# A change to a kernel

A Trainium2 kernel in Tile for eight cores. Each change is traced through the code before it is run; then its result is given, and at the end why.

## The inputs

From the reference program:

~~~python
D_MODEL = 1024
BATCH = 1
SEQ = 256
DEPTH = 2
CTX_LEN = 256
GRID_W = 64
HEAD_DIM = 64
N_MOD = 9
D_FF = 2816
EPS = 1e-6
NEG_INF = -1e30
NA_HEADS = 4
NA_WIN_H_MAX = 8
NA_WIN_W = 16
NA_QCB = 16
NA_KCB = 32
NA_WIDTH = NA_HEADS * HEAD_DIM
POOL_WINDOWS = (2, 4, 8, 16)
POOL_GROUPS = 4
POOL_WIDTH = 256
POOL_GC = POOL_WIDTH // POOL_GROUPS
GQA_Q_HEADS = 8
GQA_KV_HEADS = 2
GQA_GROUP = GQA_Q_HEADS // GQA_KV_HEADS
GQA_QB = 128
GQA_Q_WIDTH = GQA_Q_HEADS * HEAD_DIM
GQA_KV_WIDTH = GQA_KV_HEADS * HEAD_DIM
ROPE_THETA = 10000.0
OFF_A_Q = 0
OFF_A_K = OFF_A_Q + NA_WIDTH
OFF_A_V = OFF_A_K + NA_WIDTH
OFF_B_U = OFF_A_V + NA_WIDTH
OFF_C_Q = OFF_B_U + POOL_WIDTH
OFF_C_K = OFF_C_Q + GQA_Q_WIDTH
OFF_C_V = OFF_C_K + GQA_KV_WIDTH
D_IN = OFF_C_V + GQA_KV_WIDTH
D_MIX = NA_WIDTH + POOL_WIDTH + GQA_Q_WIDTH
kernel_name = 'hybrid_na_pool_gqa_macaron_dit'
_drawn_inputs = setup_float32
def setup_float32(seed: int = 0) -> dict:
    key = jax.random.key(0)
    ks = jax.random.split(key, 20)
    nrm = jax.random.normal
    f32 = jnp.float32
    return {
        'x': nrm(ks[0], (BATCH, SEQ, D_MODEL), f32),
        'c': nrm(ks[1], (BATCH, D_MODEL), f32),
        'ctx': nrm(ks[2], (BATCH, CTX_LEN, D_MODEL), f32),
        'c_ctx': nrm(ks[3], (D_MODEL,), f32),
        'w_ada': nrm(ks[4], (DEPTH, D_MODEL, N_MOD * D_MODEL), f32) * D_MODEL ** -0.5,
        'b_ada': nrm(ks[5], (DEPTH, N_MOD * D_MODEL), f32) * 0.02,
        'norm_g': 1.0 + 0.05 * nrm(ks[6], (DEPTH, 3, D_MODEL), f32),
        'ffn1_up': nrm(ks[7], (DEPTH, D_MODEL, 2 * D_FF), f32) * D_MODEL ** -0.5,
        'ffn1_down': nrm(ks[8], (DEPTH, D_FF, D_MODEL), f32) * D_FF ** -0.5,
        'ffn2_up': nrm(ks[9], (DEPTH, D_MODEL, 2 * D_FF), f32) * D_MODEL ** -0.5,
        'ffn2_down': nrm(ks[10], (DEPTH, D_FF, D_MODEL), f32) * D_FF ** -0.5,
        'w_in': nrm(ks[11], (DEPTH, D_MODEL, D_IN), f32) * D_MODEL ** -0.5,
        'w_out': nrm(ks[12], (DEPTH, D_MIX, D_MODEL), f32) * D_MIX ** -0.5,
        'na_rpb': nrm(ks[13], (DEPTH, NA_HEADS, 2 * NA_WIN_H_MAX - 1, 2 * NA_WIN_W - 1), f32) * 0.1,
        'pool_w': nrm(ks[14], (DEPTH, POOL_GROUPS, POOL_GC, POOL_GC), f32) * POOL_GC ** -0.5,
        'pool_scale': 1.0 + 0.1 * nrm(ks[15], (DEPTH, POOL_WIDTH), f32),
        'q_norm_g': 1.0 + 0.05 * nrm(ks[16], (DEPTH, HEAD_DIM), f32),
        'k_norm_g': 1.0 + 0.05 * nrm(ks[17], (DEPTH, HEAD_DIM), f32),
        'final_g': 1.0 + 0.05 * nrm(ks[18], (D_MODEL,), f32),
    }
def setup_float32(seed=0):
    import zlib
    import numpy as np
    out = dict(_drawn_inputs(seed))
    spreads = {}
    factors = {'na_rpb': 8.0, 'q_norm_g': 8.0, 'k_norm_g': 8.0}
    for name, (base, spread) in spreads.items():
        noise = np.random.default_rng([zlib.crc32(name.encode()), seed]).standard_normal(out[name].shape)
        drawn = base * np.exp(spread * noise) if base else spread * noise
        out[name] = __import__('jax').numpy.asarray(drawn.astype(out[name].dtype))
    for name, factor in factors.items():
        out[name] = (out[name] * factor).astype(out[name].dtype)
    return out
def setup_inputs():
    return {k: jnp.asarray(v).astype(jnp.bfloat16) for k, v in setup_float32(0).items()}
~~~

## The kernel

This version passes the check below. Parts that the changes do not touch are left out, as marked.

~~~python
import numpy as np
import concourse.bass as bass
from concourse import mybir
BF = mybir.dt.bfloat16
F32 = mybir.dt.float32
FH = mybir.dt.float16
ALU = mybir.AluOpType
ACTF = mybir.ActivationFunctionType
AXX = mybir.AxisListType.X
AX8 = ("core_a", "core_b", "hbm")
AX4 = ("core_a", "core_b")
GROUPS = [list(range(8))]
EPS = 1e-6
def input_shard_spec():
    return {
        "c": (None, AX8),
        "c_ctx": (AX8,),
        "w_ada": (None, AX8, None),
        "ffn1_down": (None, AX8, None),
        "ffn2_down": (None, AX8, None),
        "w_in": (None, AX8, None),
        "w_out": (None, None, AX8),
# ... lines 23 to 27 left out
def _bf16(a):
    import ml_dtypes
    return np.ascontiguousarray(a, dtype=np.float32).astype(ml_dtypes.bfloat16)
def _tables():
# ... lines 32 to 46 left out
    m = np.tile(m[None, :, None, :], (2, 1, 4, 1)).reshape(128, 256)
# ... lines 48 to 57 left out
    for r in range(8):
# ... lines 59 to 62 left out
        M = np.zeros((n, n), np.float32)
# ... lines 64 to 70 left out
def kernel(tc, ins, outs):
    nc = tc.nc
    out = outs[0]
    T = _tables()
# ... lines 75 to 78 left out
    wk = es.enter_context(tc.sbuf_pool(name="wk", bufs=2))
    pp = es.enter_context(tc.psum_pool(name="pp", bufs=2))
    def ps(tag="ms", dt=F32):
        return pp.tile([128, 512] if dt == F32 else [128, 1024], dt, name=tag, tag=tag, bufs={"up": 4, "dn": 2, "ms": 2}[tag])
    V, S, G, PE, SY = nc.vector, nc.scalar, nc.gpsimd, nc.tensor, nc.sync
# ... lines 84 to 97 left out
    for l in range(2):
        for i in range(3):
            for s in (0, 1):
# ... lines 101 to 106 left out
                hg[l, i, s] = cp.tile([128, 8, 258], FH, name=f"hg{l}{i}{s}")
                st[l, i, s] = cp.tile([128, 256], BF, name=f"st{l}{i}{s}")
        for i in (0, 2):
            for s in (0, 1):
# ... lines 111 to 115 left out
                ar[l, i, s] = cp.tile([128, 8, 256], FH, name=f"ar{l}{i}{s}")
        for s in (0, 1):
# ... lines 118 to 122 left out
            oa[l, s] = cp.tile([128, 8, 256], FH, name=f"oa{l}{s}")
    mr = [cp.tile([128, 8, n], F32, name=f"mr{j}") for j, n in enumerate((32, 6, 8, 18))]
    sh = [cp.tile([128, 8, 2], FH, name=f"sh{l}") for l in range(2)]
    wi = [cp.tile([128, 8, 448], BF, name=f"wi{l}") for l in range(2)]
    fo = ar[0, 0, 1]
    fs = cp.tile([128, 2, 8], F32, name="fs")
# ... lines 129 to 133 left out
    def bcast(dst, src, **kw):
        s_ = next(semi)
        inc = cc.remote_dma_broadcast_einops(dst, src, remote_sem=s_, **kw)
        cc.wait_inc(s_, inc, acquire=[dst])
# ... lines 138 to 140 left out
    WINDOW = 7000
    DEP = mybir.DependencyInfo(mybir.DependencyClass.Sync, mybir.DependencyReason.DATA)
    def mm(*a, **kw):
        st_["pe"] = PE.matmul(*a, **kw)
    def wl1(out_, in_, mark):
# ... lines 146 to 150 left out
        if mark is not None:
            tc.add_manual_dep(i_.ins, mark.ins.name, DEP, reason="pace")
            if n < 600:
                return
            if len(paced) >= 4:
                tc.add_manual_dep(i_.ins, paced[-4][0].ins.name, DEP, reason="pace")
# ... lines 157 to 159 left out
        for prev, m in reversed(paced):
            a += m
            if a > WINDOW:
                tc.add_manual_dep(i_.ins, prev.ins.name, DEP, reason="pace")
                break
        paced.append((i_, n))
    def warm(n):
        p_ = ps()
        for _ in range(n):
            mm(p_[:, 0:400], lhsT=cb[:, 0:128], rhs=cb[:, 0:400], start=True, stop=True)
    def wl(out_, in_):
        if st_["now"]:
            wl1(out_, in_, None)
        else:
            lq.append((out_, in_))
    def tick(n=1):
        ptick(2)
        if st_["now"]:
            return
        while n > 0 and lq:
            o_, i_ = lq.pop(0)
            if callable(o_):
                o_()
                continue
            wl1(o_, i_, st_["pe"])
            n -= 1 if o_.shape[0] * o_.shape[-1] > 128 * 256 else 0.34
    pq = []
    def ptick(n=1):
        while n > 0 and pq:
            pq.pop(0)()
            n -= 1
    def later(f):
        lq.append((f, None))
    def flush():
        while lq:
            tick(1)
    mhalf = cp.tile([128, 1], F32, name="mhalf")
    V.memset(mhalf[:], -0.5)
    tl = wk.tile([128, 1], F32, name="tl", bufs=1)
    S.activation(out=tl[:], in_=mhalf[:], func=ACTF.Tanh)
    cb = cp.tile([128, 656], BF, name="cb")
    SY.dma_start(out=cb[:, 0:400], in_=cb_d[:, 0:400])
    xf = {}
    def load_xf(s, f):
        xf[s] = wk.tile([128, 2, 1024], BF, name=f"xf{s}", tag="arsend", bufs=2)
        for a in range(2):
            f(out=xf[s][:, a, :], in_=ins["ctx" if s else "x"][0, a * 128:a * 128 + 128, :])
    load_xf(1, SY.dma_start)
    crow = cp.tile([128, 2], BF, name="crow")
    SY.dma_start(out=crow[:, 0:1], in_=ins["c"][0].unsqueeze(1))
    SY.dma_start(out=crow[:, 1:2], in_=ins["c_ctx"][:].unsqueeze(1))
    wada = [wp.tile([128, 9216], BF, name=f"wada{l}", tag="wada", bufs=1) for l in range(2)]
    SY.dma_start(out=wada[0][:, 0:2048], in_=ins["w_ada"][0, :, 0:2048])
    eye, anti, ones, sel, msk = cb[:, 0:128], cb[:, 128:256], cb[:, 256:384], cb[:, 384:400], cb[:, 400:656]
    ch = cp.tile([128, 256], FH, name="ch")
    eyeh, onesh = ch[:, 0:128], ch[:, 128:256]
    brow = cp.tile([128, 2, 128], BF, name="brow")
    V.memset(brow[:], 0.0)
    grow = cp.tile([128, 128], BF, name="grow")
    V.memset(grow[:], 0.0)
    grow2 = cp.tile([128, 128], BF, name="grow2")
# ... lines 221 to 225 left out
    def load_xin(s):
        xin[s] = wk.tile([128, 2, 128], BF, name=f"xin{s}", tag="qkn", bufs=2)
        wl(xin[s][:], ins["ctx" if s else "x"][0][:, bass.ds(pid * 128, 128)].rearrange("(a p) f -> p a f", p=128))
    V.tensor_copy(eyeh, eye)
    V.tensor_copy(onesh, ones)
    up, dn, wo, wraw = {}, {}, {}, {}
    def load_up(l, i):
        t = wp.tile([128, 8, 704], BF, name=f"up{l}{i}", tag="up", bufs=2)
        src = ins["ffn1_up" if i == 0 else "ffn2_up"]
        for b, k in [(b, k) for b in (0, 1) for k in (0, 2, 4, 6)] if (l, i) == (0, 0) else [(b, k) for k in (0, 2, 4, 6) for b in (0, 1)]:
            if (l, i, b, k) == (0, 0, 1, 0):
                load_xf(0, lambda out, in_: wl(out, in_))
            wl(t[:, k:k + 2, b * 352:b * 352 + 352],
               src[l, k * 128:k * 128 + 256, bass.ds(pid * 352 + b * 2816, 352)].rearrange("(k p) f -> p k f", p=128))
        up[l, i] = t
    def load_dn(l, i):
        t = wp.tile([128, 3, 1024], BF, name=f"dn{l}{i}", tag="dn", bufs=2)
        src = ins["ffn1_down" if i == 0 else "ffn2_down"]
        for j in range(2):
            wl(t[:, j, :], src[l, j * 128:j * 128 + 128, :])
        wl(t[0:96, 2, :], src[l, 256:352, :])
        dn[l, i] = t
    def load_win(l):
        wraw[l] = wk.tile([128, 1792], BF, name="wraw", tag="wraw", bufs=1)
        wl(wraw[l][:, 0:1024], ins["w_in"][l, :, 0:1024])
        wl(wraw[l][:, 1024:1792], ins["w_in"][l, :, 1024:1792])
    def load_ada(l, a, b, n):
        w = (b - a) // n
        for q in range(n):
            wl(wada[l][:, a + q * w:a + q * w + w], ins["w_ada"][l, :, a + q * w:a + q * w + w])
    def stage_win(l):
        w = wraw[l]
        sg = wk.tile([128, 8, 448], BF, name="wsg", tag="wsg", bufs=1)
# ... lines 259 to 270 left out
    def send_win(l, sg):
        ptick(99)
        bcast(wi[l][:], sg[:], rearrange="R p S f -> S p R f")
    def load_wo(l):
        t = wp.tile([128, 8, 2, 128], BF, name=f"wo{l}", tag="wo", bufs=2)
        src = ins["w_out"]
        for x_ in range(2):
            wl(t[0:64, :, x_, :], src[l, 512:1024, :].rearrange("(r p) d -> p r d", p=64))
        t2 = t[64:128].rearrange("p (g h) x d -> p g h x d", h=2)
        oas = src[l, 0:256, :].rearrange("(g p) d -> p g d", p=64)
        obs = src[l, 256:512, :].rearrange("(g p) d -> p g d", p=64)
        for h_ in range(2):
            wl(t2[:, :, h_, h_, :], oas)
            wl(t2[:, :, h_, 1 - h_, :], obs)
        wo[l] = t
    C, X = 1, 0
    th = wk.tile([128, 2], F32, name="cth")
    S.activation(out=th[:], in_=crow[:], func=ACTF.Tanh, scale=0.5)
    sc2 = cp.tile([128, 2], F32, name="sc2")
    V.scalar_tensor_tensor(out=sc2[:], in0=th[:], scalar=1.0, in1=crow[:], op0=ALU.add, op1=ALU.mult)
    scb = cp.tile([128, 2], FH, name="scb")
    V.tensor_scalar(out=scb[:], in0=sc2[:], scalar1=0.5, scalar2=None, op0=ALU.mult)
    mod = [cp.tile([128, 9, 2], F32, name=f"mod{l}") for l in range(2)]
    gs = [cp.tile([128, 3, 2], F32, name=f"gs{l}") for l in range(2)]
    ggs = {}
    gT = cp.tile([128, 16], F32, name="gT")
    bT = [cp.tile([128, 72], F32, name=f"bT{l}") for l in range(2)]
    h = [cp.tile([128, 256], F32, name=f"h{s}") for s in range(2)]
    ssend = {}
    HALF = ((1, 1, 0), (1, 2, 0))
    for l in range(2):
        for i in range(3):
            for s in range(2):
                if (l, i, s) in hg and (l, i) != (0, 0):
                    ssend[l, i, s] = cp.tile([128, 258], FH, name=f"ss{l}{i}{s}")
                    z_ = 129 if (l, i, s) in HALF else 257
                    V.memset(ssend[l, i, s][:, z_:z_ + 1], 0.0)
    e2 = cp.tile([2, 2, 128], BF, name="e2")
    V.tensor_copy(e2[:], cb[0:2, 0:2].unsqueeze(2).to_broadcast([2, 2, 128]))
    def prep_b(l):
        p_ = ps(dt=BF)
        PE.transpose(p_[:, 0:128], brow[:, l, :], eye)
        V.tensor_copy(bT[l][:], p_[:, 0:72])
    gF = cp.tile([128, 8], F32, name="gF")
    def prep_g():
        p_ = ps(dt=BF)
        PE.transpose(p_[:, 0:128], grow[:], eye)
        V.tensor_copy(gT[:, 0:6], p_[:, 0:6])
        V.tensor_copy(gF[:], p_[:, 8:16])
    ms0, xT = {}, {}
    def x_sq(s):
        m_ = wk.tile([128, 2], F32, name="xms", bufs=2)
        for a in range(2):
            S.activation(out=wada[0][:, s * 1024:s * 1024 + 1024], in_=xf[s][:, a, :], func=ACTF.Square, accum_out=m_[:, a:a + 1])
        ms0[s] = m_
    def x_rstd(s):
        ms = wk.tile([128, 2], F32, name="ms", bufs=2)
        V.tensor_scalar(out=ms[:], in0=ms0[s][:], scalar1=1.0 / 1024, scalar2=EPS, op0=ALU.mult, op1=ALU.add)
        rc = wk.tile([128, 2], F32, name="rc", bufs=2)
        G.tensor_tensor(out=rc[:], in0=ms[:], in1=mhalf[:].to_broadcast([128, 2]), op=ALU.pow)
        rcs[0, 0, s] = (rc, None)
    def x_T(s):
        xT[s] = [ps("dn", BF), ps("dn", BF)]
        for k in range(8):
            for a in range(2):
                PE.transpose(xT[s][k // 4][:, (k % 4) * 256 + a * 128:(k % 4) * 256 + a * 128 + 128], xf[s][:, a, k * 128:k * 128 + 128], eye)
    mF = cp.tile([128, 8, 2, 2], F32, name="mF")
    gsF = cp.tile([128, 8, 2], F32, name="gsF")
    def x_mods():
        V.tensor_reduce(out=mF[:].rearrange("p j m s -> p (j m s)"), in_=mr[0][:].rearrange("p r f -> p f r"), axis=AXX, op=ALU.add)
        V.scalar_tensor_tensor(out=gsF[:], in0=mF[:, :, 1, :], scalar=1.0, in1=gF[:].unsqueeze(2).to_broadcast([128, 8, 2]), op0=ALU.add, op1=ALU.mult)
    def x_G(s, vs):
        for k in range(8):
            o_, i_ = hg[0, 0, s][:, k, 0:256], xT[s][k // 4][:, (k % 4) * 256:(k % 4) * 256 + 256]
            if k in vs:
                V.tensor_scalar(out=o_, in0=i_, scalar1=gsF[:, k, s:s + 1], scalar2=None, op0=ALU.mult)
            else:
                S.activation(out=o_, in_=i_, func=ACTF.Copy, scale=gsF[:, k, s:s + 1])
        G.tensor_copy(hg[0, 0, s][:, :, 256:257], mF[:, :, 0, s:s + 1])
    def prep_vecs2():
        p_ = ps(dt=BF)
        PE.transpose(p_[:, 0:128], grow2[:], eye)
        V.tensor_copy(gT[:, 6:10], p_[:, 6:10])
    def prep_x(s):
        p_ = ps(dt=BF)
        for a in range(2):
            PE.transpose(p_[:, a * 128:a * 128 + 128], xin[s][:, a, :], eye)
        S.copy(h[s][:], p_[:, 0:256])
    def mods(l, m0, m1, dst):
        n = m1 - m0
        p_ = ps("up")
# ... lines 362 to 366 left out
        snd = wk.tile([128, 8, n * 2], F32, name=f"msnd_{n}", bufs=1)
# ... lines 368 to 375 left out
    def mods_in(l, m0, m1, dst):
        V.tensor_reduce(out=mod[l][:, m0:m1, :].rearrange("p m s -> p (m s)"), in_=dst[:].rearrange("p r f -> p f r"), axis=AXX, op=ALU.add)
    def mod_vecs(l, i0, i1):
        n = i1 - i0
        V.scalar_tensor_tensor(out=gs[l][:, i0:i1, :], in0=mod[l][:].rearrange("p (i m) s -> p i m s", m=3)[:, i0:i1, 1, :], scalar=1.0,
                               in1=gT[:, l * 3 + i0:l * 3 + i1].unsqueeze(2).to_broadcast([128, n, 2]), op0=ALU.add, op1=ALU.mult)
        for i in range(i0, i1):
            for s in range(2):
                if (l, i, s) in ssend:
                    z_ = 128 if (l, i, s) in HALF else 256
                    G.tensor_copy(ssend[l, i, s][:, z_:z_ + 1], mod[l][:, 3 * i, s:s + 1])
    def gate(l, m):
        G.tensor_scalar(out=mod[l][:, m, :], in0=mod[l][:, m, :], scalar1=0.25, scalar2=None, op0=ALU.mult)
    nxt = lambda l, i: (l, i + 1) if i < 2 else (l + 1, 0)
    def pre_h(l, i, s):
        l2, i2 = nxt(l, i)
        gg = cp.tile([128, 1], F32, name=f"gg{l}{i}{s}")
        g2 = gs[l2][:, i2, s:s + 1] if l2 < 2 else gT[:, 6:7]
        G.tensor_tensor(out=gg[:], in0=mod[l][:, 3 * i + 2, s:s + 1], in1=g2, op=ALU.mult)
        hG = wk.tile([128, 256], F32, name=f"hG{s}", bufs=1)
        V.tensor_scalar(out=hG[:], in0=h[s][:], scalar1=g2, scalar2=None, op0=ALU.mult)
        ggs[l, i, s] = (gg, hG)
    sqs = {}
    def stats_sq(l, i, s):
        sqs[l, i, s] = wk.tile([128, 256], BF, name="sq")
        S.activation(out=sqs[l, i, s][:], in_=h[s][:], func=ACTF.Square)
    def STAT(l, i, s):
        sq = sqs[l, i, s]
        p_ = ps()
        mm(p_[0:16, 0:256], lhsT=sel, rhs=sq[:], start=True, stop=True)
        ss_ = wk.tile([16, 256], BF, name="stsend", bufs=3)
        S.copy(ss_[:], p_[0:16, 0:256])
        bcast(st[l, i, s][:], ss_[:], repeat="R p f -> S (R p) f")
    def upd_h(l, i, s, p_):
        l2, i2 = nxt(l, i)
        gg, hG = ggs[l, i, s]
        if l2 < 2:
            sd = ssend[l2, i2, s]
            V.scalar_tensor_tensor(out=sd[:, 0:256], in0=p_[:, 0:256], scalar=gg[:], in1=hG[:], op0=ALU.mult, op1=ALU.add)
            bcast(hg[l2, i2, s][:], sd[:], repeat="R p f -> S p R f")
        V.scalar_tensor_tensor(out=h[s][:], in0=p_[:, 0:256], scalar=mod[l][:, 3 * i + 2, s:s + 1], in1=h[s][:], op0=ALU.mult, op1=ALU.add)
        if l2 < 2:
            stats_sq(l2, i2, s)
    def first_h(s):
        sd = ssend[0, 0, s]
        V.tensor_scalar(out=sd[:, 0:256], in0=h[s][:], scalar1=gs[0][:, 0, s:s + 1], scalar2=None, op0=ALU.mult)
        bcast(hg[0, 0, s][:], sd[:], repeat="R p f -> S p R f")
    rcs, Rs = {}, {}
    def rstd_col(l, i, s):
        pc = ps()
        for t in range(2):
            mm(pc[:, t:t + 1], lhsT=st[l, i, s][:, t * 128:t * 128 + 128], rhs=ones[:, 0:1], start=True, stop=True)
        ms = wk.tile([128, 2], F32, name="ms", bufs=2)
        V.tensor_scalar(out=ms[:], in0=pc[:, 0:2], scalar1=1.0 / 1024, scalar2=EPS, op0=ALU.mult, op1=ALU.add)
        rc = wk.tile([128, 2], F32, name="rc", bufs=2)
        G.tensor_tensor(out=rc[:], in0=ms[:], in1=mhalf[:].to_broadcast([128, 2]), op=ALU.pow)
        rcs[l, i, s] = (rc, None)
    def rstd_dg(l, i, s):
        rc = rcs[l, i, s][0]
        dg = wk.tile([128, 2, 128], FH, name="dg", bufs=2)
        for t in range(2):
            V.tensor_scalar(out=dg[:, t, :], in0=eyeh, scalar1=rc[:, t:t + 1], scalar2=None, op0=ALU.mult)
        rcs[l, i, s] = (rc, dg)
    def rstd_row(l, i, s):
        rc, dg = rcs[l, i, s]
        p_ = ps()
        mm(p_[:, 0:256], lhsT=onesh, rhs=dg[:].rearrange("p t c -> p (t c)"), start=True, stop=True)
        R = wk.tile([128, 256], F32, name="Rt", bufs=2)
        S.copy(R[:], p_[:, 0:256])
        Rs[l, i, s] = R
    hids, upst, dnst = {}, {}, {}
    def U(l, i, s, t, part):
        w = 128 if t < 2 else 96
        x_ = hg[l, i, s]
        W = up[l, i]
        if t == 0 and part == 0:
            hids[l, i, s] = wk.tile([128, 3, 256], FH, name="hid", bufs=2)
        p_ = ps("up")
        off = 352 * part + t * 128
        for k in range(8):
            mm(p_[0:w, 0:257], lhsT=W[:, k, off:off + w], rhs=x_[:, k, 0:257], start=(k == 0), stop=(k == 7))
        upst[l, i, s, t, part] = p_
        tick()
    zcs = {}
    def Ea(l, i, s, t):
        w = 128 if t < 2 else 96
        pa = upst[l, i, s, t, 0]
        za = wk.tile([128, 256], FH, name="za")
        zc = wk.tile([128, 256], FH, name="zc")
        th = wk.tile([128, 256], FH, name="th")
        ba = wk.tile([128, 1], F32, name="ba", bufs=3)
        V.tensor_copy(ba[0:w], pa[0:w, 256:257])
        V.tensor_tensor(out=za[0:w], in0=pa[0:w, 0:256], in1=Rs[l, i, s][0:w], op=ALU.mult)
        S.activation(out=zc[0:w], in_=za[0:w], func=ACTF.Identity, bias=ba[0:w])
        S.activation(out=th[0:w], in_=zc[0:w], func=ACTF.Tanh, scale=0.5)
        zcs[l, i, s, t] = (zc, th)
    def Eb(l, i, s, t):
        w = 128 if t < 2 else 96
        pb = upst[l, i, s, t, 1]
        zb = wk.tile([128, 256], FH, name="zb")
        V.tensor_tensor(out=zb[0:w], in0=pb[0:w, 0:256], in1=Rs[l, i, s][0:w], op=ALU.mult)
        zcs[l, i, s, t] += (zb,)
    def Ew(l, i, s, t):
        w = 128 if t < 2 else 96
        pb = upst[l, i, s, t, 1]
        zc, th, zb = zcs[l, i, s, t]
        ww = wk.tile([128, 256], FH, name="ww")
        V.scalar_tensor_tensor(out=ww[0:w], in0=zb[0:w], scalar=pb[0:w, 256:257], in1=zc[0:w], op0=ALU.add, op1=ALU.mult)
        zcs[l, i, s, t] = (th, ww)
    def Eh(l, i, s, t):
        w = 128 if t < 2 else 96
        th, ww = zcs[l, i, s, t]
        V.scalar_tensor_tensor(out=hids[l, i, s][0:w, t, :], in0=th[0:w], scalar=1.0, in1=ww[0:w], op0=ALU.add, op1=ALU.mult)
    def U0(l, i, s):
        U(l, i, s, 0, 0)
        if (l, i, s) not in rcs:
            rstd_col(l, i, s)
        U(l, i, s, 0, 1)
    def U1(l, i, s):
        U(l, i, s, 1, 0)
        rstd_dg(l, i, s)
        rstd_row(l, i, s)
        Ea(l, i, s, 0)
        Eb(l, i, s, 0)
        Ea(l, i, s, 1)
        U(l, i, s, 1, 1)
    def U2(l, i, s):
        Ew(l, i, s, 0)
        Eb(l, i, s, 1)
        Eh(l, i, s, 0)
        U(l, i, s, 2, 0)
        Ea(l, i, s, 2)
        Ew(l, i, s, 1)
        Eh(l, i, s, 1)
        U(l, i, s, 2, 1)
    def U3(l, i, s):
        Eb(l, i, s, 2)
        Ew(l, i, s, 2)
        Eh(l, i, s, 2)
    def dmm(l, i, s, p_, j, t):
        w = 128 if t < 2 else 96
        o_ = (j % 2) * 256
        mm(p_[:, o_:o_ + 256], lhsT=dn[l, i][0:w, t, j * 128:j * 128 + 128], rhs=hids[l, i, s][0:w, t, :],
                  start=(t == 0 and j % 2 == 0), stop=(t == 2), skip_group_check=True)
    def D1(l, i, s):
        pl = [ps("up"), ps("up"), ps("dn"), ps("dn")]
        dnst[l, i, s] = pl
        for t in range(2):
            for j in range(8):
                dmm(l, i, s, pl[j // 2], j, t)
            tick()
    def D2(l, i, s):
        pl = dnst[l, i, s]
        sd = wk.tile([128, 8, 256], FH, name="arsend", tag="arsend", bufs=2)
        for j in range(8):
            dmm(l, i, s, pl[j // 2], j, 2)
            if j % 2:
                b = j // 2
                (S.copy if b != 1 else V.tensor_copy)(sd[:, 2 * b:2 * b + 2, :].rearrange("p j f -> p (j f)"), pl[b][:])
        bcast(ar[l, i, s][:], sd[:], rearrange="R p S f -> S p R f")
        tick()
    def SUM(l, i, s):
        p_ = ps()
        for r in range(8):
            mm(p_[:, 0:256], lhsT=eyeh, rhs=ar[l, i, s][:, r, :], start=(r == 0), stop=(r == 7))
        tick()
        upd_h(l, i, s, p_)
    gq = cp.tile([128, 2, 2, 64], BF, name="gq")
    tabc = [cp.tile([128, 2, 2, 64], F32, name=f"tabc{l}") for l in range(2)]
    tabs = [cp.tile([128, 2, 2, 64], F32, name=f"tabs{l}") for l in range(2)]
    gcx = [cp.tile([128, 2, 64], F32, name=f"gcx{l}") for l in range(2)]
    biasm = [cp.tile([128, 256], BF, name=f"biasm{l}") for l in range(2)]
    poolw = cp.tile([64, 2, 64], BF, name="poolw")
    pmt = cp.tile([128, 2, 128], FH, name="pmt")
    rope = wk.tile([128, 2, 2, 64], F32, name="rope", bufs=1)
    def mixer_loads():
        wl(cb[:, 400:656], cb_d[:, 400:656])
        wl(grow2[6:7, :], ins["final_g"][:].unsqueeze(0))
        wl(grow2[8:10, 0:64], ins["pool_scale"][:, :])
        wl(rope[:], rope_d[:, :, :, :])
        for j, nm in ((0, "q_norm_g"), (1, "k_norm_g")):
            wl(gq[:, :, j, :], ins[nm][:, :].unsqueeze(0).to_broadcast([128, 2, 64]))
        wl(poolw[:], ins["pool_w"][:, 0, :, :].rearrange("l c d -> c l d"))
        wl(pmt[:], pm_d[bass.ds(pid, 1), :, :, :].rearrange("a p s t -> p (a s) t"))
        for l in range(2):
            base = ins["na_rpb"][l, 0, :, :]
            for q in range(2):
                off = l * 465 + (7 - q) * 31 + 15 - 63 - (pid % 2) * 62
                wl(biasm[l][q * 64:q * 64 + 64, :].rearrange("p (r c) -> p r c", c=64),
                   bass.AP(base.tensor, off, [[1, 64], [31, 4], [1, 64]]))
    def consts_v(l):
        for j in range(2):
            V.tensor_scalar(out=gcx[l][:, j, :], in0=gq[:, l, j, :], scalar1=0.125 if j == 0 else 1.0, scalar2=None, op0=ALU.mult)
    def consts_g(l):
        def tt(o_, a, b, op):
            pq.append(lambda: G.tensor_tensor(out=o_, in0=a, in1=b, op=op))
        f = lambda ap, y: ap.rearrange("p (x y c) -> p x y c", y=2, c=16)[:, :, y, :]
        for t in range(2):
            tt(tabc[l][:, t], rope[:, 0, t, :].unsqueeze(1).to_broadcast([128, 2, 64]), gcx[l][:], ALU.mult)
            for j in range(2):
                for x_ in range(2):
                    tt(f(tabs[l][:, t, j, :], x_), f(rope[:, 1, t, :], x_), f(gcx[l][:, j, :], 1 - x_), ALU.mult)
        tt(biasm[l][:], biasm[l][:], msk, ALU.add)
    biasB = {}
    def win_bias(l):
        p_ = ps()
        for k in range(8):
            mm(p_[0:2, 0:320], lhsT=sh[l][:, k, :], rhs=wi[l][:, k, 0:320], start=(k == 0), stop=(k == 7))
        for s in (C, X):
            t = wk.tile([128, 320], F32, name=f"biasB{s}", bufs=1)
            biasB[l, s] = t
        hl = wk.tile([2, 2, 320], BF, name="biasHL", tag="arsend", bufs=2)
        V.tensor_copy(hl[:, 0, :], p_[0:2, 0:320])
        V.tensor_tensor(out=hl[:, 1, :], in0=p_[0:2, 0:320], in1=hl[:, 0, :], op=ALU.subtract)
        return hl
    def win_bias2(l, hl):
        for s in (C, X):
            p_ = ps()
            mm(p_[:, 0:320], lhsT=e2[:, s, :], rhs=hl[:, 0, :], start=True, stop=False)
            mm(p_[:, 0:320], lhsT=e2[:, s, :], rhs=hl[:, 1, :], start=False, stop=True)
            S.copy(biasB[l, s][:], p_[:, 0:320])
    need_q = lambda l, s: not (l == 1 and s == 1)
    kcT, kaT, qcT, qaT, vv, qkn, oss = {}, {}, {}, {}, {}, {}, {}
    ppl = {}
    xts = {}
    def P0t(l, s, t, col=True):
        if s == 1 and t == 0:
            kcT[l] = wk.tile([64, 512], FH, name="kcT", bufs=1)
            kaT[l] = wk.tile([64, 512], FH, name="kaT", bufs=1)
        c0, c1 = (0, 320) if need_q(l, s) else (64, 256)
        if t == 0 and col:
            rstd_col(l, 1, s)
        p_ = ps("up")
        for k in range(8):
            mm(p_[:, c0:c1], lhsT=(HH[1, t][:, k, 0:128] if (l, 1, s) in HALF else hg[l, 1, s][:, k, t * 128:t * 128 + 128]), rhs=wi[l][:, k, c0:c1], start=(k == 0), stop=(k == 7))
        tick()
        ppl[l, s, t] = p_
    def XT(l, s, t):
        j0 = 0 if need_q(l, s) else 1
        if t == 0:
            xts[l, s] = (wk.tile([128, 2, 2, 64], F32, name="xt", bufs=2), wk.tile([128, 2, 2], F32, name="rq"))
        xt, rq = xts[l, s]
        rc = rcs[l, 1, s][0]
        V.scalar_tensor_tensor(out=xt[:, t, j0:2].rearrange("p a c -> p (a c)"), in0=ppl[l, s, t][:, j0 * 64:128], scalar=rc[:, t:t + 1], in1=biasB[l, s][:, j0 * 64:128], op0=ALU.mult, op1=ALU.add)
        sq = wk.tile([128, 2, 64], BF, name="sqk", bufs=2)
        for j in range(j0, 2):
            S.activation(out=sq[:, j, :], in_=xt[:, t, j, :], func=ACTF.Square, scale=0.125, accum_out=rq[:, t, j:j + 1])
    def RQ(l, s, t):
        xt, rq = xts[l, s]
        j0 = 0 if need_q(l, s) else 1
        G.tensor_scalar(out=rq[:, t, j0:2], in0=rq[:, t, j0:2], scalar1=EPS, scalar2=None, op0=ALU.add)
        G.tensor_tensor(out=rq[:, t, j0:2], in0=rq[:, t, j0:2], in1=mhalf[:].to_broadcast([128, 2 - j0]), op=ALU.pow)
    qkA = {}
    def AR(l, s):
        xt, rq = xts[l, s]
        j0 = 0 if need_q(l, s) else 1
        x4 = xt[:].rearrange("p t j c -> p (t j) c")
        A = wk.tile([128, 4, 64], F32, name="ropeA", bufs=1)
        A4 = A[:].rearrange("p (t j) c -> p t j c", j=2)
        if s == 0:
            V.tensor_tensor(out=A[:], in0=x4, in1=tabc[l][:].rearrange("p t j c -> p (t j) c"), op=ALU.mult)
            B = wk.tile([128, 4, 64], F32, name="ropeB", bufs=1)
            f = lambda ap, yy: ap.rearrange("p a (x y c) -> p (a x) y c", y=2, c=16)[:, :, yy, :]
            for y in range(2):
                V.tensor_tensor(out=f(B[:], y), in0=f(x4, 1 - y), in1=f(tabs[l][:].rearrange("p t j c -> p (t j) c"), y), op=ALU.mult)
            V.tensor_tensor(out=A[:], in0=A[:], in1=B[:], op=ALU.add)
        else:
            V.tensor_tensor(out=A4[:, :, j0:2, :], in0=xt[:, :, j0:2, :], in1=gcx[l][:, j0:2, :].unsqueeze(1).to_broadcast([128, 2, 2 - j0, 64]), op=ALU.mult)
        qkA[l, s] = (A, rq)
    def P0w(l, s):
        A, rq = qkA[l, s]
        j0 = 0 if need_q(l, s) else 1
        qk = wk.tile([128, 4, 64], FH, name="qkn", tag="qkn", bufs=2)
        q4 = lambda t: t[:].rearrange("p (t j) c -> p t j c", j=2)[:, :, j0:2, :]
        V.tensor_tensor(out=q4(qk), in0=q4(A), in1=rq[:, :, j0:2].unsqueeze(3).to_broadcast([128, 2, 2 - j0, 64]), op=ALU.mult)
        qkn[l, s] = qk
    def VV(l, s):
        rc = rcs[l, 1, s][0]
        vv[l, s] = wk.tile([128, 2, 192], FH, name=f"vu{s}")
        c1 = 320 if need_q(l, s) else 256
        for t in range(2):
            V.scalar_tensor_tensor(out=vv[l, s][:, t, 0:c1 - 128], in0=ppl[l, s, t][:, 128:c1], scalar=rc[:, t:t + 1], in1=biasB[l, s][:, 128:c1], op0=ALU.mult, op1=ALU.add)
    def PK(l, s):
        p_ = ps("up")
        if (l, 1, s) in HALF:
            for a, n in ((0, 129), (1, 128)):
                for k in range(8):
                    mm(p_[:, a * 130:a * 130 + n], lhsT=wi[l][:, k, 320:448], rhs=HH[1, a][:, k, 0:n], start=(k == 0), stop=(k == 7))
        else:
            for k in range(8):
                mm(p_[:, 0:257], lhsT=wi[l][:, k, 320:448], rhs=hg[l, 1, s][:, k, 0:257], start=(k == 0), stop=(k == 7))
        ppl[l, s, 2] = p_
        tick()
    def PKv(l, s):
        p_ = ppl[l, s, 2]
        z = wk.tile([128, 256], F32, name="zqk", tag="zqk", bufs=1)
        bq = wk.tile([128, 1], F32, name="bq")
        if (l, 1, s) in HALF:
            V.tensor_tensor(out=z[:].rearrange("p (a c) -> p a c", a=2), in0=p_[:, 0:260].rearrange("p (a c) -> p a c", a=2)[:, :, 0:128],
                            in1=Rs[l, 1, s][:].rearrange("p (a c) -> p a c", a=2), op=ALU.mult)
            V.tensor_copy(bq[:], p_[:, 128:129])
        else:
            V.tensor_tensor(out=z[:], in0=p_[:, 0:256], in1=Rs[l, 1, s][:], op=ALU.mult)
            V.tensor_copy(bq[:], p_[:, 256:257])
        S.activation(out=kaT[l][:, s * 256:s * 256 + 256], in_=z[64:128, :], func=ACTF.Identity, bias=bq[64:128])
        if need_q(l, s):
            qaT[l, s] = wk.tile([64, 128], FH, name=f"qaT{s}")
            V.tensor_scalar(out=qaT[l, s][:], in0=z[0:64, bass.ds(myh, 128)], scalar1=bq[0:64], scalar2=0.125, op0=ALU.add, op1=ALU.mult)
    def TR(l, s):
        qk = qkn[l, s]
        p_ = ps("ms", FH)
        for j in (1, 0):
            for t in range(2):
                if j == 0 and not need_q(l, s):
                    continue
                PE.transpose(p_[0:64, (j * 2 + t) * 128:(j * 2 + t) * 128 + 128], qk[:, 2 * t + j, :], eyeh)
        S.copy(kcT[l][:, s * 256:s * 256 + 256], p_[0:64, 256:512])
        if need_q(l, s):
            qcT[l, s] = wk.tile([64, 256], FH, name=f"qcT{s}")
            V.tensor_copy(qcT[l, s][:], p_[0:64, 0:256])
    Pst = {}
    def SC(l, s, u):
        k0 = 0 if s == 0 else 256
        nk = 512 - k0
        if (l, s) not in oss:
            oss[l, s] = wk.tile([128, 256], FH, name="osend", bufs=2)
        sp = ps("dn" if (s == 1 and u == 2) else "up")
        if u < 2:
            mm(sp[:, 0:nk], lhsT=qcT[l, s][:, u * 128:u * 128 + 128], rhs=kcT[l][:, k0:512], start=True, stop=True)
        else:
            mm(sp[:, 0:nk], lhsT=qaT[l, s][:], rhs=kaT[l][:, k0:512], start=True, stop=(s == 1))
            if s == 0:
                mm(sp[:, 0:256], lhsT=anti, rhs=biasm[l][:], start=False, stop=True)
        nm = wk.tile([128, 1], F32, name="nm", bufs=3)
        tick()
        Pst[l, s, u] = (sp, nm, nk)
    def SX(l, s, u):
        sp, nm, nk = Pst[l, s, u]
        V.tensor_reduce(out=nm[:], in_=sp[:, 0:nk], axis=AXX, op=ALU.max, negate=True)
        P = wk.tile([128, 512], FH, name="P", bufs=3)
        sm = wk.tile([128, 1], F32, name="sm", bufs=3)
        S.activation(out=P[:, 0:nk], in_=sp[:, 0:nk], func=ACTF.Exp, bias=nm[:], accum_out=sm[:])
        Pst[l, s, u] = (P, sm, nk)
    def SN(l, s, u):
        P, sm, nk = Pst[l, s, u]
        V.reciprocal(out=sm[:], in_=sm[:])
        V.tensor_scalar(out=P[:, 0:nk], in0=P[:, 0:nk], scalar1=sm[:], scalar2=None, op0=ALU.mult)
        Pst[l, s, u] = P
    def TP(l, s, u):
        nt = 4 if s == 0 else 2
        P = Pst[l, s, u]
        tp = ps("dn", FH)
        for t in range(nt):
            PE.transpose(tp[:, t * 128:t * 128 + 128], P[:, t * 128:t * 128 + 128], eyeh)
        PT = wk.tile([128, 4, 128], FH, name="PT", bufs=2)
        S.copy(PT[:, 0:nt, :].rearrange("p a b -> p (a b)"), tp[:, 0:nt * 128])
        Pst[l, s, u] = PT
    def PV(l, s, u):
        nt = 4 if s == 0 else 2
        PT = Pst[l, s, u]
        os_ = oss[l, s]
        op = ps()
        for t in range(nt):
            kt = t + (0 if s == 0 else 2)
            vu = vv[l, 0 if kt < 2 else 1]
            vo = 0 if u < 2 else 64
            mm(op[0:64, 0:128], lhsT=vu[:, kt % 2, vo:vo + 64], rhs=PT[:, t, :], start=(t == 0), stop=(t == nt - 1))
        if u < 2:
            S.copy(os_[0:64, u * 128:u * 128 + 128], op[0:64, 0:128])
        else:
            V.tensor_copy(os_[64:128, bass.ds(myh, 128)], op[0:64, 0:128])
    def POOL(l, s):
        yp = ps()
        for t in range(2):
            mm(yp[0:64, 0:128], lhsT=vv[l, s][:, t, 128:192], rhs=pmt[:, t, :], start=(t == 0), stop=(t == 1))
        y = wk.tile([64, 128], FH, name="ypool")
        S.copy(y[:], yp[0:64, 0:128])
        Pst[l, s, 3] = y
    def POOL2(l, s):
        if (l, s) not in oss:
            oss[l, s] = wk.tile([128, 256], FH, name="osend", bufs=2)
        zp = ps()
        mm(zp[0:64, 0:128], lhsT=poolw[:, l, :], rhs=Pst[l, s, 3][:], start=True, stop=True)
        V.tensor_scalar(out=oss[l, s][64:128, bass.ds(oth, 128)], in0=zp[0:64, 0:128], scalar1=gT[0:64, 8 + l:9 + l], scalar2=None, op0=ALU.mult)
    def OSEND(l, s):
        bcast(oa[l, s][:], oss[l, s][:], repeat="R p f -> S p R f")
    def WO(l, s):
        p_ = ps()
        for hh in range(2):
            for r in range(8):
                mm(p_[:, hh * 128:hh * 128 + 128], lhsT=wo[l][:, r, hh, :], rhs=oa[l, s][:, r, hh * 128:hh * 128 + 128], start=(r == 0), stop=(r == 7))
        tick()
        upd_h(l, 1, s, p_)
    def shift_bcast(l):
        t = wk.tile([128, 2], FH, name="shs")
        V.tensor_copy(t[:], mod[l][:, 3, :])
        bcast(sh[l][:], t[:], repeat="R p f -> S p R f")
    flat = lambda t: t[:].rearrange("p r f -> p (r f)")
    HH = {}
    for l, i, s in HALF:
        HH[i, 0] = flat(hg[l, i, s])[:, 0:1040].rearrange("p (r f) -> p r f", f=130)
        HH[i, 1] = flat(hg[l, i, s])[:, 1040:2064].rearrange("p (r f) -> p r f", f=128)
    cut = lambda t, a: flat(t)[:, a * 1024:a * 1024 + 1024].rearrange("p (r f) -> p r f", f=128)
    half = lambda ap, a: ap[:, a * 128:a * 128 + 128]
    OA = [cut(oa[1, X], a) for a in range(2)]
    AA = {(i, a): cut(ar[1, i, X], a) for a in range(2) for i in (0, 2)}
    FO = [cut(fo, a) for a in range(2)]
    def hOSEND(a):
        bcast(OA[a], half(oss[1, X], a), repeat="R p f -> S p R f")
    def hWO(a):
        p_ = ps()
        for r in range(8):
            mm(p_[:, 0:128], lhsT=wo[1][:, r, a, :], rhs=OA[a][:, r, :], start=(r == 0), stop=(r == 7))
        return p_
    def hUPD(i, a, p_):
        gg, hG = ggs[1, i, X]
        sd = ssend[1, i + 1, X]
        V.scalar_tensor_tensor(out=sd[:, a * 130:a * 130 + 128], in0=p_[:, 0:128], scalar=gg[:], in1=half(hG, a), op0=ALU.mult, op1=ALU.add)
        bcast(HH[i + 1, a], sd[:, 0:130] if a == 0 else sd[:, 130:258], repeat="R p f -> S p R f")
        V.scalar_tensor_tensor(out=half(h[X], a), in0=p_[:, 0:128], scalar=mod[1][:, 3 * i + 2, X:X + 1], in1=half(h[X], a), op0=ALU.mult, op1=ALU.add)
    def hSTAT(i, a):
        sq = wk.tile([128, 256], BF, name="sq")
        S.activation(out=sq[:, 0:128], in_=half(h[X], a), func=ACTF.Square)
        p_ = ps()
        mm(p_[0:16, 0:128], lhsT=sel, rhs=sq[:, 0:128], start=True, stop=True)
        ss_ = wk.tile([16, 256], BF, name="stsend", bufs=3)
        S.copy(ss_[:, 0:128], p_[0:16, 0:128])
        bcast(half(st[1, i, X], a), ss_[:, 0:128], repeat="R p f -> S (R p) f")
    R2 = {}
    def hCOL(i, a):
        if a == 0:
            rcs[1, i, X] = (wk.tile([128, 2], F32, name="rc", bufs=2), wk.tile([128, 2, 128], FH, name="dg", bufs=2))
        rc, dg = rcs[1, i, X]
        pc = ps()
        mm(pc[:, 0:1], lhsT=half(st[1, i, X], a), rhs=ones[:, 0:1], start=True, stop=True)
        ms = wk.tile([128, 2], F32, name="ms", bufs=2)
        V.tensor_scalar(out=ms[:, 0:1], in0=pc[:, 0:1], scalar1=1.0 / 1024, scalar2=EPS, op0=ALU.mult, op1=ALU.add)
        G.tensor_tensor(out=rc[:, a:a + 1], in0=ms[:, 0:1], in1=mhalf[:], op=ALU.pow)
    def hDG(i, a):
        rc, dg = rcs[1, i, X]
        V.tensor_scalar(out=dg[:, a, :], in0=eyeh, scalar1=rc[:, a:a + 1], scalar2=None, op0=ALU.mult)
    def hROW(i, a):
        p_ = ps()
        mm(p_[:, 0:128], lhsT=onesh, rhs=rcs[1, i, X][1][:, a, :], start=True, stop=True)
        R = wk.tile([128, 256], F32, name="Rt", bufs=2)
        S.copy(R[:, 0:128], p_[:, 0:128])
        R2[a] = R
    ub = {}
    b6 = cp.tile([128, 2, 3], F32, name="b6")
    hh_ = {}
    def hU(a, t, part):
        w = 128 if t < 2 else 96
        if t == 0:
            ub[a, part] = ps("up")
        n = 129 if a == 0 else 128
        o_ = t * 130
        off = 352 * part + t * 128
        for k in range(8):
            mm(ub[a, part][0:w, o_:o_ + n], lhsT=up[1, 2][:, k, off:off + w], rhs=HH[2, a][:, k, 0:n], start=(k == 0), stop=(k == 7))
    def ubv(a, part, t0, t1, w, c0=0, c1=128):
        return ub[a, part][0:w, 0:390].rearrange("p (t c) -> p t c", c=130)[:, t0:t1, c0:c1]
    eo = {}
    def hEm(a, part, t0, t1):
# ... lines 839 to 842 left out
        z = wk.tile([128, 2, 128], FH, name="zb" if part else "za")
        V.tensor_tensor(out=z[0:w, 0:n, :], in0=ubv(a, part, t0, t1, w), in1=R2[a][0:w, 0:128].unsqueeze(1).to_broadcast([w, n, 128]), op=ALU.mult)
        eo[a, part, t0] = z
        if part == 0:
            zc = wk.tile([128, 2, 128], FH, name="zc")
            th = wk.tile([128, 2, 128], FH, name="th")
# ... lines 849 to 852 left out
    def hEh(a, t0, t1):
        w = 128 if t1 < 3 else 96
        n = t1 - t0
        if t0 == 0:
            hh_[a] = wk.tile([128, 3, 256], FH, name="hid", bufs=2)
        zb = eo[a, 1, t0]
        zc, th = eo[a, 2, t0]
        ww = wk.tile([128, 2, 128], FH, name="ww")
        for t in range(n):
            V.scalar_tensor_tensor(out=ww[0:w, t, :], in0=zb[0:w, t, :], scalar=b6[0:w, 1, t0 + t:t0 + t + 1], in1=zc[0:w, t, :], op0=ALU.add, op1=ALU.mult)
        V.scalar_tensor_tensor(out=hh_[a][0:w, t0:t1, 0:128], in0=th[0:w, 0:n, :], scalar=1.0, in1=ww[0:w, 0:n, :], op0=ALU.add, op1=ALU.mult)
    def hdm(i, a, hid, ts):
        pl, sdf = eo["pl", i, a]
        for t in ts:
            w = 128 if t < 2 else 96
            for j in range(8):
                o_ = (j % 4) * 128
                mm(pl[j // 4][:, o_:o_ + 128], lhsT=dn[1, i][0:w, t, j * 128:j * 128 + 128], rhs=hid[0:w, t],
                   start=(t == 0 and j % 4 == 0), stop=(t == 2), skip_group_check=True)
                if t == 2 and j % 4 == 3:
# ... lines 873 to 877 left out
    def hD0(i, a):
        pl = [ps("dn"), ps("dn")] if a == 0 else [ps("up"), ps("up")]
        sd = wk.tile([128, 8, 256], FH, name="arsend", tag="arsend", bufs=2)
        eo["pl", i, a] = (pl, flat(sd))
    def hD(a):
        hD0(2, a)
        hdm(2, a, hh_[a][:, :, 0:128], (0, 1, 2))
    def hSUM(i, a):
        p_ = ps()
        for r in range(8):
            mm(p_[:, 0:128], lhsT=eyeh, rhs=AA[i, a][:, r, :], start=(r == 0), stop=(r == 7))
        return p_
    def hF1(a):
        p_ = hSUM(2, a)
        gg, hG = ggs[1, 2, X]
        V.scalar_tensor_tensor(out=half(h[X], a), in0=p_[:, 0:128], scalar=mod[1][:, 8, X:X + 1], in1=half(h[X], a), op0=ALU.mult, op1=ALU.add)
        sq = wk.tile([128, 256], BF, name="sq")
        S.activation(out=sq[:, 0:128], in_=half(h[X], a), func=ACTF.Square)
        hf = wk.tile([128, 256], FH, name="hf", bufs=1) if a == 0 else eo["hf"]
# ... lines 897 to 899 left out
        mm(p2[:, 0:1], lhsT=sq[:, 0:128], rhs=ones[:, 0:1], start=True, stop=True)
        p_ = ps("dn", FH)
        PE.transpose(p_[:, 0:128], half(hf, a), eyeh)
        fss = wk.tile([128, 2], F32, name="fss", bufs=1) if a == 0 else eo["fss"]
# ... lines 904 to 906 left out
        fsd = wk.tile([128, 256], FH, name="fsd", bufs=1) if a == 0 else eo["fsd"]
        eo["fsd"] = fsd
        V.tensor_copy(half(fsd, a), p_[:, 0:128])
        bcast(FO[a], half(fsd, a), repeat="R p f -> S p R f")
    def hF2(a):
        rf = wk.tile([128, 1], F32, name="rf", bufs=2)
        V.tensor_reduce(out=rf[:], in_=fs[:, a, :], axis=AXX, op=ALU.add)
        G.tensor_tensor(out=rf[:], in0=rf[:], in1=mhalf[:], op=ALU.pow)
        o = wk.tile([128, 8, 128], BF, name="oout", tag="arsend", bufs=2)
        V.tensor_scalar(out=o[:], in0=FO[a], scalar1=rf[:], scalar2=None, op0=ALU.mult)
        (SY if a == 0 else S).dma_start(out=out[0, a * 128:a * 128 + 128, :].rearrange("p (r d) -> p r d", d=128), in_=o[:])
    load_up(0, 0)
    load_dn(0, 0)
    load_win(0)
    load_ada(0, 2048, 5120, 3)
    load_ada(0, 5120, 9216, 4)
    st_["now"] = False
    x_T(C)
    prep_b(0)
    mods(0, 0, 2, mr[0])
    prep_g()
    warm(7)
    x_mods()
    x_G(C, (0, 2, 4, 5, 7))
    x_sq(C)
    x_rstd(C)
    U(0, 0, C, 0, 0)
    prep_b(1)
    rstd_dg(0, 0, C)
    U(0, 0, C, 1, 0)
    rstd_row(0, 0, C)
    Ea(0, 0, C, 0)
    U(0, 0, C, 2, 0)
    Ea(0, 0, C, 1)
    U(0, 0, C, 0, 1)
    sg = stage_win(0)
    send_win(0, sg)
    x_T(X)
    Eb(0, 0, C, 0)
    Ew(0, 0, C, 0)
    Ea(0, 0, C, 2)
    Eh(0, 0, C, 0)
    U(0, 0, C, 1, 1)
    Eb(0, 0, C, 1)
    Ew(0, 0, C, 1)
    Eh(0, 0, C, 1)
    x_G(X, (0, 1, 2, 3))
    U(0, 0, C, 2, 1)
    x_sq(X)
    load_xin(C)
    load_xin(X)
    mixer_loads()
    load_wo(0)
    load_up(0, 2)
    load_dn(0, 2)
    load_win(1)
    load_ada(1, 0, 9216, 9)
    later(lambda: load_up(1, 0))
    later(lambda: load_dn(1, 0))
    later(lambda: load_wo(1))
    later(lambda: load_up(1, 2))
    later(lambda: load_dn(1, 2))
    mods(0, 2, 5, mr[1])
    U3(0, 0, C)
    D1(0, 0, C)
    x_rstd(X)
    U0(0, 0, X)
    D2(0, 0, C)
    prep_x(C)
    prep_x(X)
    U1(0, 0, X)
    consts_v(0)
    mods_in(0, 2, 5, mr[1])
    gate(0, 2)
    mod_vecs(0, 1, 2)
    shift_bcast(0)
    pre_h(0, 0, C)
    U2(0, 0, X)
    consts_g(0)
    SUM(0, 0, C)
    U3(0, 0, X)
    pre_h(0, 0, X)
    D1(0, 0, X)
    STAT(0, 1, C)
    prep_vecs2()
    hl = win_bias(0)
    D2(0, 0, X)
    mods(0, 5, 9, mr[2])
    P0t(0, C, 0)
    win_bias2(0, hl)
    XT(0, C, 0)
    RQ(0, C, 0)
    P0t(0, C, 1)
    XT(0, C, 1)
    RQ(0, C, 1)
    rstd_dg(0, 1, C)
    AR(0, C)
    SUM(0, 0, X)
    PK(0, C)
    P0w(0, C)
    VV(0, C)
    rstd_row(0, 1, C)
    TR(0, C)
    PKv(0, C)
    POOL(0, C)
    STAT(0, 1, X)
    SC(0, C, 0); SC(0, C, 1); SC(0, C, 2)
    SX(0, C, 0); SX(0, C, 1); SN(0, C, 0)
    SX(0, C, 2); SN(0, C, 1); SN(0, C, 2)
    POOL2(0, C)
    P0t(0, X, 0, col=False)
    TP(0, C, 0)
    TP(0, C, 1)
    mods_in(0, 5, 9, mr[2])
    gate(0, 8)
    mod_vecs(0, 2, 3)
    pre_h(0, 1, C)
    PV(0, C, 0); TP(0, C, 2); PV(0, C, 1); PV(0, C, 2)
    OSEND(0, C)
    rstd_col(0, 1, X)
    P0t(0, X, 1)
    XT(0, X, 0)
    RQ(0, X, 0)
    XT(0, X, 1)
    RQ(0, X, 1)
    rstd_dg(0, 1, X)
    AR(0, X)
    PK(0, X)
    WO(0, C)
    P0w(0, X)
    VV(0, X)
    rstd_row(0, 1, X)
    TR(0, X)
    PKv(0, X)
    POOL(0, X)
    SC(0, X, 0); SC(0, X, 1); SC(0, X, 2)
    STAT(0, 2, C)
    SX(0, X, 0); SX(0, X, 1); SN(0, X, 0)
    POOL2(0, X)
    sg = stage_win(1)
    U(0, 2, C, 0, 0)
    TP(0, X, 0)
    SX(0, X, 2); SN(0, X, 1); SN(0, X, 2)
    TP(0, X, 1)
    rstd_col(0, 2, C)
    U(0, 2, C, 0, 1)
    pre_h(0, 1, X)
    PV(0, X, 0); TP(0, X, 2); PV(0, X, 1)
    PV(0, X, 2)
    OSEND(0, X)
    U1(0, 2, C)
    WO(0, X)
    U2(0, 2, C)
    STAT(0, 2, X)
    send_win(1, sg)
    U3(0, 2, C)
    mods(1, 0, 9, mr[3])
    D1(0, 2, C)
    U0(0, 2, X)
    D2(0, 2, C)
    U1(0, 2, X)
    mods_in(1, 0, 9, mr[3])
    gate(1, 2); gate(1, 8)
    mod_vecs(1, 0, 3)
    pre_h(0, 2, C)
    U2(0, 2, X)
    SUM(0, 2, C)
    U3(0, 2, X)
    pre_h(0, 2, X)
    shift_bcast(1)
    consts_v(1)
    D1(0, 2, X)
    STAT(1, 0, C)
    D2(0, 2, X)
    consts_g(1)
    pre_h(1, 0, C)
    U0(1, 0, C); U1(1, 0, C)
    SUM(0, 2, X)
    pre_h(1, 0, X)
    U2(1, 0, C)
    STAT(1, 0, X)
    U3(1, 0, C)
    D1(1, 0, C)
    U0(1, 0, X)
    D2(1, 0, C)
    U1(1, 0, X); U2(1, 0, X)
    SUM(1, 0, C)
    U3(1, 0, X)
    for a in range(2):
        hD0(0, a)
        hdm(0, a, hids[1, 0, X][:, :, a * 128:a * 128 + 128], (0, 1))
    STAT(1, 1, C)
    for a in range(2):
        hdm(0, a, hids[1, 0, X][:, :, a * 128:a * 128 + 128], (2,))
    hl = win_bias(1)
    P0t(1, C, 0)
    for a in range(2):
        hUPD(0, a, hSUM(0, a))
    win_bias2(1, hl)
    XT(1, C, 0)
    RQ(1, C, 0)
    P0t(1, C, 1)
    hSTAT(1, 0)
    hSTAT(1, 1)
    XT(1, C, 1)
    RQ(1, C, 1)
    VV(1, C)
    rstd_dg(1, 1, C)
    AR(1, C)
    PK(1, C)
    P0t(1, X, 0, col=False)
    hCOL(1, 0)
    P0w(1, C)
    P0t(1, X, 1)
    hCOL(1, 1)
    XT(1, X, 0)
    RQ(1, X, 0)
    XT(1, X, 1)
    RQ(1, X, 1)
    rstd_row(1, 1, C)
    TR(1, C)
    PKv(1, C)
    hDG(1, 0)
    hDG(1, 1)
    AR(1, X)
    pre_h(1, 1, X)
    ptick(99)
    PK(1, X)
    P0w(1, X)
    VV(1, X)
    rstd_row(1, 1, X)
    TR(1, X)
    PKv(1, X)
    POOL(1, X)
    SC(1, X, 0); SC(1, X, 1); SC(1, X, 2)
    SX(1, X, 0); SX(1, X, 1); SN(1, X, 0)
    POOL2(1, X)
    TP(1, X, 0)
    SX(1, X, 2); SN(1, X, 1); SN(1, X, 2)
    TP(1, X, 1)
    PV(1, X, 0); TP(1, X, 2); PV(1, X, 1); PV(1, X, 2)
    hOSEND(0)
    hOSEND(1)
    warm(5)
    flush()
    pa = hWO(0)
    pb = hWO(1)
    hUPD(1, 0, pa)
    hUPD(1, 1, pb)
    hSTAT(2, 0)
    hSTAT(2, 1)
    pre_h(1, 2, X)
    hU(0, 0, 0)
    hU(0, 1, 0)
    hCOL(2, 0)
    hDG(2, 0)
    hU(0, 2, 0)
    hCOL(2, 1)
    hU(0, 0, 1)
    hU(0, 1, 1)
    hROW(2, 0)
    hDG(2, 1)
    hU(0, 2, 1)
    hEm(0, 0, 0, 2)
    hEm(0, 1, 0, 2)
    hEm(0, 0, 2, 3)
    hROW(2, 1)
    hU(1, 0, 0)
    hU(1, 1, 0)
    hU(1, 2, 0)
    hEh(0, 0, 2)
    hEm(0, 1, 2, 3)
    hEh(0, 2, 3)
    hEm(1, 0, 0, 2)
    hU(1, 0, 1)
    hU(1, 1, 1)
    hU(1, 2, 1)
    hEm(1, 1, 0, 2)
    hEm(1, 0, 2, 3)
    hEh(1, 0, 2)
    hEm(1, 1, 2, 3)
    hEh(1, 2, 3)
    hD(0)
    hD(1)
    warm(2)
    hF1(0)
    hF1(1)
    hF2(0)
    hF2(1)
    es.close()
~~~

## The check

Each version is built for the chip and then run in the instruction-level simulator with its race detector on. The run must end, and the outputs must be finite and agree with the reference within bounds. A version can fail by a data race, a semaphore race, a deadlock, NaN or inf, wrong values, a read of memory that it has not written, or a refusal by the build. The simulator fills memory that was never written with NaN and refuses most reads of bytes that still belong to an earlier tile. Tile gives a tile its slot at its first write; tiles of one tag take their slots in the order in which the code first writes them, while other ready work may be reordered; a deadlock over slots is found when the kernel is built. The race detector takes semaphore waits and drains, with what follows from them, as order. Queue order serves between TensorE's matmuls and transposes, except in the row-tile case below; on another engine it does not order a compute instruction's write after an earlier compute instruction's read, whatever the distance. It also counts as data races, when nothing orders them, two engines on one PSUM bank and 32-partition quadrant, reads included; two matmuls from different row tiles of one tiling mode into one bank and quadrant; and two Pool instructions in which different Q7 cores both read or both write the same 16 partitions, the cores being counted from each operand's start partition. A wait on an engine's compute instruction covers its earlier compute instructions. Most reads of SBUF or PSUM bytes last written under another tensor's name are refused, padding included.

## Change 1, to the kernel above

~~~diff
--- before.py
+++ after.py
@@ -578,13 +578,13 @@
         tt(biasm[l][:], biasm[l][:], msk, ALU.add)
     biasB = {}
     def win_bias(l):
-        p_ = ps()
+        p_ = ps("dn")
         for k in range(8):
             mm(p_[0:2, 0:320], lhsT=sh[l][:, k, :], rhs=wi[l][:, k, 0:320], start=(k == 0), stop=(k == 7))
         for s in (C, X):
             t = wk.tile([128, 320], F32, name=f"biasB{s}", bufs=1)
             biasB[l, s] = t
-        hl = wk.tile([2, 2, 320], BF, name="biasHL", tag="arsend", bufs=2)
+        hl = wk.tile([2, 2, 320], BF, name="biasHL", tag="wsg", bufs=1)
         V.tensor_copy(hl[:, 0, :], p_[0:2, 0:320])
         V.tensor_tensor(out=hl[:, 1, :], in0=p_[0:2, 0:320], in1=hl[:, 0, :], op=ALU.subtract)
         return hl
@@ -1107,8 +1107,8 @@
     RQ(1, C, 0)
     P0t(1, C, 1)
     hSTAT(1, 0)
+    XT(1, C, 1)
     hSTAT(1, 1)
-    XT(1, C, 1)
     RQ(1, C, 1)
     VV(1, C)
     rstd_dg(1, 1, C)
@@ -1117,13 +1117,13 @@
     P0t(1, X, 0, col=False)
     hCOL(1, 0)
     P0w(1, C)
+    rstd_row(1, 1, C)
     P0t(1, X, 1)
     hCOL(1, 1)
     XT(1, X, 0)
     RQ(1, X, 0)
     XT(1, X, 1)
     RQ(1, X, 1)
-    rstd_row(1, 1, C)
     TR(1, C)
     PKv(1, C)
     hDG(1, 0)
~~~

### Trace

1. The diff in order.
 - Hunk 1a: `win_bias` takes its PSUM tile as `ps("dn")` (2 slots) instead of "ms" (2 slots). `[0:2, 0:320]` is used.
 - Hunk 1b: `hl` moves from tag "arsend" (2 slots) to "wsg" (1 slot), shared with `sg` of `stage_win`.
 - Hunk 2: `XT(1, C, 1)` goes ahead of `hSTAT(1, 1)`; tags sqk, rq and xt against sq, stsend and "ms".
 - Hunk 3: `rstd_row(1, 1, C)` goes ahead of `P0t(1, X, 1)` and `hCOL(1, 1)`; one "ms" bank and one "Rt" slot.

2. Hunk 1a, layer 0. The order is `D1(0, 0, X)`, `STAT(0, 1, C)`, `prep_vecs2()`, `hl = win_bias(0)`, `D2(0, 0, X)`. D1 has `pl = [ps("up"), ps("up"), ps("dn"), ps("dn")]`, and its t=0 matmuls write all four banks. Both "dn" slots are therefore held when `win_bias(0)` wants a third tile. They are freed only by the copies in D2, which stand later in the code. Does this form a cycle?

3. What D2 needs: `dmm(..., 2)` reads `dn[0, 0]`, loaded at the start, and `hids[0,0,X]` at t=2, written by `U3(0, 0, X)` before D1. The copies write `sd`, tag "arsend". The "arsend" order is now xf1, xf0, sd of `D2(0,0,C)`, sd of `D2(0,0,X)`. Nothing in that chain comes from `win_bias`, and `hl` is no longer ahead of `sd` in that tag.

4. Could a pacing edge close the cycle? `st_["pe"]` becomes the last `win_bias` matmul, but `win_bias` has no `tick()`. The next tick is at the end of D2, after `dmm` has replaced the mark. So no load on D2's path hangs on `win_bias`. The first-write order in "dn" is pl[2], pl[3], then `p_`; D2 makes no new "dn" tile. Tile may issue the ready D2 matmuls and copies before the blocked matmul. The result is a delay; the edges are acyclic.

5. After that, `p_` is read by `V.tensor_copy(hl[:, 0, :], ...)` and the subtract, then freed. The next "dn" tile is in `TP(0, C, 0)`, later. "ms" and "up" orders: `win_bias2(0)` and then `SUM(0, 0, X)` wait for it, but D2 needs no "ms" tile, so these do not loop back.

6. Layer 1: `hD0(0, 0)` takes two "dn" and `hD0(0, 1)` two "up". Both `hdm(..., (2,))` calls precede `win_bias(1)`. Their evacuation lines are left out and are not guessed at, but they do not follow `win_bias(1)`. A "dn" slot comes free without it.

7. PSUM contents: eight matmuls with `start=(k == 0)` fill 320 fp32 columns, 1,280 of 2,048 bytes, in one bank. The first clears the written bits over the bank and quadrant 0, as the Trainium skill's PSUM page states. No other group is open in that bank after the slot passes over. Only rows 0:2 are read.

8. Hunk 1b: first writes in "wsg" are sg(0), hl(0), sg(1), hl(1). sg(0) is last read by the broadcast in `send_win(0, sg)`, after `ptick(99)` has emptied its pending pieces. hl(0) is last read in `win_bias2(0)`, before `stage_win(1)`. `send_win(1, sg)` precedes `win_bias(1)`. Each holder ends before the next begins, and the release covers the broadcast's source read.

9. Size and names: `hl` needs 2·320·2 = 1,280 bytes; `sg` is 8·448·2 = 7,168. Both halves of `hl` are fully written on two partitions before the matmuls read them. Does sg(1) now lie over foreign bytes? It is sent whole, so it must be written whole; sg(0), from the same function, had no earlier writer in its slot. Some lines of `stage_win` are left out.

10. Hunk 2: `XT(1, C, 1)` reads `ppl[1, C, 1]`, `rc` and `biasB`, all written earlier. `hSTAT(1, 1)` shares none of its tiles. `RQ(1, C, 1)` still follows.

11. Hunk 3: `rstd_row(1, 1, C)` reads `dg` from `rstd_dg(1, 1, C)`, still earlier. "Rt" order stays C then X, and the reader `PKv(1, C)` stays later. The C `dg` is freed sooner. The "ms" bank falls between the two `hCOL` banks, each emptied by one small op; no operand comes from later code.

12. Forecast: a pass. The riskiest new access is the "dn" tile of `win_bias(0)` between D1 and D2. It is closed by `dmm(l, i, s, pl[j // 2], j, 2)` and its copies depending on nothing from `win_bias`; if the scheduler failed to pull them ahead, the failure would be a deadlock at build.

Verdict before the run: it passes the check (chance of passing: 72 in 100).

### Result

The version deadlocked.

~~~text
concourse.bass_interp.DeadlockException: Deadlock detected!
Tile dn_749 (needed by I-750, InstMatmult from kernel.py::144) is waiting for a slot of tag 'dn' (without tag= or offset=, a tile's tag is its name) of pool 'pp' (bufs=2); all of that tag's slots are held by dn_716, dn_717.
If the tiles on a line above must be live at the same time, raise bufs= for their tag or give some of them another tag.
Core 0, ins I-751, InstMatmult from kernel.py::144 deadlocked waiting for instruction I-750, InstMatmult from kernel.py::144 to start in instruction I-751
Core 0, ins I-752, InstMatmult from kernel.py::144 deadlocked waiting for instruction I-751, InstMatmult from kernel.py::144 to start in instruction I-752
Core 0, ins I-761, InstTensorCopy from kernel.py::588 deadlocked waiting for instruction I-757, InstMatmult from kernel.py::144 to complete in instruction I-761
Core 0, ins I-762, InstTensorTensor from kernel.py::589 deadlocked waiting for instruction I-761, InstTensorCopy from kernel.py::588 to complete in instruction I-762
Core 0, ins I-764, InstMatmult from kernel.py::144 deadlocked waiting for instruction I-757, InstMatmult from concourse/k
~~~

## Trying a fix

The message says that `dn_749`, needed by matmul I-750, finds both "dn" slots held by `dn_716` and `dn_717`. I-750 to I-757 are the eight `k` matmuls of `win_bias(0)`; the holders are `pl[2]` and `pl[3]` of `D1(0, 0, X)`. Only the copies in `D2(0, 0, X)` empty them, after their t=2 matmuls. The message also has matmul I-764, likely the first of D2, waiting for I-757; the line is cut after that. So D2 is not pulled ahead, and two held tiles plus a third exceed two slots. `p_ = ps("dn")` set this off. This repair puts the evacuation before the third first write: the call moves behind D2, keeping the tag. In layer 1 both t=2 `hdm` calls already precede `win_bias(1)`.

~~~diff
--- before.py
+++ after.py
@@ -990,6 +990,6 @@
     STAT(0, 1, C)
     prep_vecs2()
+    D2(0, 0, X)
     hl = win_bias(0)
-    D2(0, 0, X)
     mods(0, 5, 9, mr[2])
     P0t(0, C, 0)
~~~

D2 now issues its last matmuls and copies before `win_bias(0)` asks for a "dn" bank, so the third tile waits only for earlier work. `hl` is still written before `win_bias2(0)`, and no broadcast changes its order. The next "dn" users, `SC(0, C, 2)` and the `TP` calls, come later. The remaining risk is the shared "wsg" slot, where left-out lines of `stage_win` must write `sg` whole, and the left-out evacuation in `hdm`; both look sound. Chance of passing: 88 in 100.

The patched version passed the check.

The run confirms that, with `D2(0, 0, X)` written first, `win_bias(0)` gets its "dn" tile and both layers pass; it was not run on a chip. The patch cures the fault for the check and keeps all three hunks. It gives up the place of the `win_bias(0)` matmuls ahead of D2. The forecast's "both look sound" was a guess at left-out lines of `stage_win` and `hdm`; no run tested a hunk alone.

## Why change 1 failed

A tile's first write needs a free slot, and what frees the slot must not wait for that write; here the copies that free it need D2's matmuls, which stand behind that write on TensorE. No data ties D2's matmuls to those of `win_bias`; kept TensorE order is the likely reason for their wait. Before the change, the "ms" tile of `win_bias(0)` followed those of `STAT(0, 1, C)` and `prep_vecs2()`, both emptied by copies already written.

On a chip. The build stops while the instructions are being ordered, so no program exists and nothing reaches a chip.

The trace in hindsight. Step 2 found the exact place: both "dn" slots held by D1 and released only by later code. Step 4 let it go with "Tile may issue the ready D2 matmuls and copies before the blocked matmul." The check allows reordering of ready work; it guarantees none. So step 4's "The result is a delay; the edges are acyclic" is false, since it counts data edges and leaves out the wait between the two groups of matmuls that the message prints. Step 12's "It is closed by" repeats that omission, though it named the right failure as its alternative.

Step 5 is also false: the next "dn" tile is not in `TP(0, C, 0)`. With `C, X = 1, 0`, `SC(0, C, 2)` takes one first through `ps("dn" if (s == 1 and u == 2) else "up")`. That slip does not bear on this failure. Step 6's conclusion for layer 1 agrees with the patched version, which keeps "dn" there and passes.

To carry over. When a change moves a PSUM tile to another tag, count the tiles of that tag still live at that line; if TensorE's written order is kept and all slots are freed only after TensorE work written later, forecast a deadlock and do not rely on the scheduler to move that work ahead.
